# A change to a kernel

A Trainium2 kernel in raw Bass. Each change is traced through the code before it is run; then its result is given, and at the end why.

## The inputs

From the reference program:

~~~python
D_MODEL = 1024
BATCH = 1
SEQ = 256
DEPTH = 2
GRID_W = 64
CTX_LEN = 256
N_HEADS = D_MODEL // 128
HEAD_DIM = 64
V_DIM = 2 * HEAD_DIM
QK_WIDTH = N_HEADS * 2 * HEAD_DIM
V_WIDTH = N_HEADS * V_DIM
F_GROUPS = 4
F_WIDTH = D_MODEL // 2
F_GROUP_DIM = F_WIDTH // F_GROUPS
IN_WIDTH = 2 * QK_WIDTH + V_WIDTH + F_WIDTH
Q_BLOCK = 128
ROPE_THETA = 10000.0
ROPE_AXIS_DIM = HEAD_DIM // 2
ROPE_HALF = ROPE_AXIS_DIM // 2
ATTN_SCALE = HEAD_DIM ** -0.5
N_EXPERTS = 16
N_GROUPS = 4
EXPERTS_PER_GROUP = N_EXPERTS // N_GROUPS
TOP_K = 2
D_EXPERT = D_MODEL // 2
EPS = 1e-6
kernel_name = "hybrid_diffattn_fourier_groupmoe_dit"
_drawn_inputs = setup_inputs
def setup_inputs(seed: int = 0) -> dict:
    key = jax.random.key(seed)
    ks = jax.random.split(key, 24)
    f32 = jnp.float32
    L, D = DEPTH, D_MODEL
    nrm = lambda k, shape, s: jax.random.normal(k, shape, f32) * s
    return {
        "x": nrm(ks[0], (BATCH, SEQ, D), 1.0),
        "c": nrm(ks[1], (BATCH, D), 1.0),
        "ctx": nrm(ks[2], (BATCH, CTX_LEN, D), 1.0),
        "c_ctx": nrm(ks[3], (D,), 1.0),
        "w_ada": nrm(ks[4], (L, D, 6 * D), 0.5 * D ** -0.5),
        "b_ada": nrm(ks[5], (L, 6 * D), 0.02),
        "g_norm1": 1.0 + nrm(ks[6], (L, D), 0.02),
        "w_in": nrm(ks[7], (L, D, IN_WIDTH), D ** -0.5),
        "lam_qk": nrm(ks[8], (L, 4, HEAD_DIM), 0.1),
        "g_subln": 1.0 + nrm(ks[9], (L, V_DIM), 0.02),
        "w_attn_out": nrm(ks[10], (L, V_WIDTH, D), V_WIDTH ** -0.5),
        "w_four_out": nrm(ks[11], (L, F_WIDTH, D), F_WIDTH ** -0.5),
        "w_gate": nrm(ks[12], (L, D, 2 * D), D ** -0.5),
        "b_gate": nrm(ks[13], (L, 2 * D), 0.02),
        "w_out": nrm(ks[14], (L, D, D), D ** -0.5),
        "g_norm2": 1.0 + nrm(ks[15], (L, D), 0.02),
        "w_router": nrm(ks[16], (D, N_EXPERTS), D ** -0.5),
        "b_router": nrm(ks[17], (N_EXPERTS,), 0.01),
        "w_e_gate": nrm(ks[18], (L, N_EXPERTS, D, D_EXPERT), D ** -0.5),
        "w_e_up": nrm(ks[19], (L, N_EXPERTS, D, D_EXPERT), D ** -0.5),
        "w_e_down": nrm(ks[20], (L, N_EXPERTS, D_EXPERT, D), D_EXPERT ** -0.5),
        "g_final": 1.0 + nrm(ks[21], (D,), 0.02),
    }
def setup_inputs(seed=0):
    import zlib
    import numpy as np
    out = dict(_drawn_inputs(seed))
    spreads = {}
    factors = {'g_norm1': 4.028, 'lam_qk': 3.019, 'g_subln': 3.098, 'b_gate': 4.179, 'g_final': 2.75}
    for name, (base, spread) in spreads.items():
        noise = np.random.default_rng([zlib.crc32(name.encode()), seed]).standard_normal(out[name].shape)
        drawn = base * np.exp(spread * noise) if base else spread * noise
        out[name] = __import__('jax').numpy.asarray(drawn.astype(out[name].dtype))
    for name, factor in factors.items():
        out[name] = (out[name] * factor).astype(out[name].dtype)
    return out
~~~

## The kernel

This version passes the check below. Parts that the changes do not touch are left out, as marked.

~~~python
import math
from contextlib import ExitStack
import numpy as np
import concourse.bass as bass
from concourse import mybir
F32 = mybir.dt.float32
F32R = mybir.dt.float32r
I32 = mybir.dt.int32
U32 = mybir.dt.uint32
ACT = mybir.ActivationFunctionType
ALU = mybir.AluOpType
AX = mybir.AxisListType
P = 128
D = 1024
KT = D // P
T = 512
SEQ = 256
DEPTH = 2
# ... lines 19 to 22 left out
NE = 16
# ... lines 24 to 28 left out
CK = 2
CW = 512
RAW = 8
SPL = 4
AG = 6 * D // CW
# ... lines 34 to 37 left out
AB = 4
WS = 4
BANKS = 7
# ... lines 41 to 46 stand in the diff
V_ROWS = 105
C_ID, C_ONE, C_TRI = 0, 128, 256
C_RC, C_RS = 384, 640
# ... lines 50 to 56 left out
def constants():
# ... lines 58 to 64 left out
    axis, half, j = d // 32, (d % 32) // 16, d % 16
# ... lines 66 to 83 left out
    t[:, C_SLOT] = p % HC
    t[:, C_ROW2] = 2 * (p % HC) + p // HC
# ... lines 86 to 88 left out
            + [("V", 0), ("V", 1), ("GA", 0), ("GA", 1), ("WA", 0), ("WA", 1), ("WO", 0), ("WO", 1)])
def stream_of(layer):
# ... lines 91 to 99 stand in the diff
def build(nc, x, c, ctx_tok, c_ctx, w_ada, b_ada, g_norm1, w_in, lam_qk, g_subln, w_attn_out,
          w_four_out, w_gate, b_gate, w_out, g_norm2, w_router, b_router, w_e_gate, w_e_up,
# ... lines 102 to 110 left out
    def view(name, shape, dt, offset):
        return nc.alloc_sbuf_tensor_at(name, shape, dt, offset=offset)
    KB = 1024
# ... lines 114 to 118 left out
    rX, rH, rQ, rV, rG = place(16 * KB), place(32 * KB), place(32 * KB), place(16 * KB), place(32 * KB)
    X = view("x_feat", [P, KT, T], F32, rX)
# ... lines 121 to 125 left out
    O = view("o_tok", [P, 4, HEADS, P], F32, rH)
# ... lines 127 to 145 left out
    ytile = view("ytile", [P, 2, D], F32, rQ + 16 * KB)
    zrow = view("zrow", [P, D], F32, rQ + 28 * KB)
    ring16 = view("ring16", [P, 16, CK, CW], F32, o_raw)
    ring8 = view("ring8", [P, RING - 16, CK, CW], F32, rH)
    xT1 = view("xT1", [P, 2, KT, P], F32, rQ + 8 * KB)
    sg1 = view("sg1", [P, 2, DE // 2], F32, rQ + 16 * KB)
    he1 = view("he1", [P, 2, DE // 2], F32, rQ + 18 * KB)
    heT1 = view("heT1", [P, 2, 2, P], F32, rQ + 20 * KB)
# ... lines 154 to 160 stand in the diff
    ot32 = view("ot32", [P, 2, T], F32, rV)
    sg = view("sg", [P, DE], F32, rV)
# ... lines 163 to 166 left out
    G = view("g_four", [P, KT, T], F32, rG)
    GA = view("g_attn", [P, KT, T], F32, rG + 16 * KB)
    Y = view("dft_y", [P, 2, FG, 2, 2 * P], F32, rG + 16 * KB)
    rt = view("rope_t", [P, 2, SEQ], F32, rG + 16 * KB)
# ... lines 171 to 177 stand in the diff
    fhT = view("fhT", [P, KE, P], F32, rH + 6 * KB)
    y2 = view("y2", [P, 4, D], F32, rG + 16 * KB)
    ada_row = [view("ada_row_h", [P, AC], F32, rH + 30 * KB), view("ada_row_v", [P, AC], F32, rV + 8 * KB)]
    ada_row.append(ada_row[0])
    xT32 = view("xT32", [P, KT, P], F32, rG)
    def small(name, shape, dt=F32):
        return view(name, shape, dt, place(int(np.prod(shape[1:])) * 4))
    vrow = view("vrow", [P, P], F32, rV)
    vrow1 = view("vrow1", [P, P], F32, rV + KB)
    vec = [small(f"vec{i}", [P, V_ROWS]) for i in range(DEPTH)]
    mod = [small(f"mod{i}", [P, 48, 2]) for i in range(DEPTH)]
# ... lines 189 to 210 left out
    zss = small("zss", [P, 3, 2])
# ... lines 212 to 227 left out
    ta = passing("ta", [P, 4, NE])
    tb = passing("tb", [P, 4, NE])
    tm = passing("tm", [P, 4])
    oh1 = passing("oh1", [P, 4, NE])
    oh2 = passing("oh2", [P, 4, NE])
    asg = passing("asg", [P, 5, NE])
    w12 = passing("w12", [P, 2, 4])
    wsum = passing("wsum", [P, 4])
    gates = small("gates", [P, 2, 4])
# ... lines 237 to 239 left out
    mrank = view("mrank", [P, 4, NE], F32, rV + 12 * KB)
    start_f = passing("start_f", [P, NE])
# ... lines 242 to 247 stand in the diff
    row_of = small("row_of", [P, NE], U32)
    most_f = passing("most_f", [P, 1])
    past = passing("past", [P, NE])
    most = small("most", [P, 1], I32)
    ps = es.enter_context(nc.psum_tensor("ps", [P, 8, 512], F32))
    ROWS = 2 * T + 4 * P
    xkeep = nc.dram_tensor("xkeep", (P, KT * T), F32).ap()
    hbuf = nc.dram_tensor("hbuf", (T, D), F32).ap()
    hsort = nc.dram_tensor("hsort", (ROWS, D), F32).ap()
    ybuf = nc.dram_tensor("ybuf", (ROWS, D), F32).ap()
    yhalf = nc.dram_tensor("yhalf", (2 * ROWS, CW), F32).ap()
    yrows = [ybuf, yhalf.rearrange("(r q) n -> r (q n)", q=2)]
    def sem(name):
        return es.enter_context(nc.semaphore(name))
# ... lines 262 to 267 left out
    filled, pad_out = sem("filled"), sem("pad_out")
# ... lines 269 to 278 left out
    n_std, aff_ready, ids_done, ids_out = sem("n_std"), sem("aff_ready"), sem("ids_done"), sem("ids_out")
    lam_in, lam_s, lam_e = sem("lam_in"), sem("lam_s"), sem("lam_e")
    a_s, a_neg, a_exp, a_comb, a_tr, a_trc, a_pv, a_oc = (
        sem(f"a_{k}") for k in ("s", "neg", "exp", "comb", "tr", "trc", "pv", "oc"))
    o_ss, o_std, o_nrm, ot_h, ot_l, m_f, m_h, m_l = per_layer(
        "o_ss", "o_std", "o_nrm", "ot_h", "ot_l", "m_f", "m_h", "m_l")
    rt_asg, rt_loc, h_out, y_free, f_sort = per_layer("rt_asg", "rt_loc", "h_out", "y_free", "f_sort")
    e_out = [[sem(f"e_out_{i}_{j}") for j in range(2)] for i in range(DEPTH)]
    picked = sem("picked")
    e_in = [sem("e_in_a"), sem("e_in_b")]
    r_in = raw_in + [sem(f"r_in{k}") for k in range(RAW, RING)]
    r_used, l_t, l_c = sem("r_used"), sem("l_t"), sem("l_c")
    e_xt, e_xh, e_xl, e_sig, e_he, e_ht, e_hh, e_hl, e_ya, e_yd = (
        sem(f"e_{k}") for k in ("xt", "xh", "xl", "sig", "he", "ht", "hh", "hl", "ya", "yd"))
    u_in, u_t, u_xa, u_xb, u_sg, u_he, u_ht, u_hc, u_y = e_in, e_xt, e_xh, e_xl, e_sig, e_he, e_ht, e_hl, e_ya
# ... lines 294 to 301 stand in the diff
    tiles = [[0, 1, 2, 3], [2, 3]]
    items = [[(h, q) for h in range(HEADS) for q in tiles[i]] for i in range(DEPTH)]
    first_item = [0, len(items[0])]
    keys = lambda q: SEQ if q < 2 else T
    def w_chunk(w, k0, n0):
        return w[k0 * P:(k0 + CK) * P, n0:n0 + CW].rearrange("(k p) n -> p k n", p=P)
# ... lines 308 to 324 left out
    r_done = lambda kind, e: r_place[(kind, e, 3)] + 1
# ... lines 326 to 345 left out
    add_tile(("vec", 0), "dve")
# ... lines 347 to 350 left out
            add_tile(("vec", 1), "dve")
# ... lines 352 to 410 left out
        before = exp0[0] // WS if slot(n) < WS else 0
        v = 16 * (before + (n - exp0[0]) // RAW + 1)
        return v if it is None else v + it * (16 * (per // RAW))
    def load(sp, n, src, it=None, per=0):
# ... lines 415 to 421 left out
        for ch in range(4):
# ... lines 423 to 436 left out
    def split_hi(act, n, it=None, per=0):
# ... lines 438 to 440 left out
        act.activation(whi(n), raw[:, slot(n), :, :], ACT.Copy).then_inc(hi_ready, 1)
    def split_lo(dve, n, it=None, per=0):
        dve.wait_ge(hi_ready, scaled(n + 1, it, per))
        dve.tensor_tensor(wlo(n), raw[:, slot(n), :, :], whi(n).bitcast(F32), ALU.subtract).then_inc(lo_ready, 1)
    def product(pe, acc, sh, sl, mh, ml, first, last):
# ... lines 446 to 451 stand in the diff
        return ps[:, b0:b0 + nb, 0:4 * cap].rearrange("p b (k t) -> p b k t", k=4)
    def spread(ap, shape):
        return ap.to_broadcast(shape)
    def load_vectors(eng, i):
        rows = [(V_C, c[0], 8), (V_C + 8, c_ctx, 8), (V_BADA, b_ada[i], 48), (V_G1, g_norm1[i], 8),
                (V_G2, g_norm2[i], 8), (V_BG, b_gate[i], 16), (V_SUB, g_subln[i], 1), (V_GF, g_final, 8)]
        for r, src, k in rows:
            eng.dma_start((vrow, vrow1)[i][r:r + k, :], src.rearrange("(k p) -> k p", p=P)).then_inc(vec_in[i], 16)
    block = es.enter_context(nc.Block())
    @block.sync
    def _(sp):
        sp.dma_start(cst[:, 0:C_TRI], consts[:, 0:C_TRI]).then_inc(cst_in, 16)
        for s_, src in enumerate((ctx_tok, x)):
            sp.dma_start(tok0[:, 2 * s_:2 * s_ + 2, :], src[0].rearrange("(t p) n -> p t n", p=P)).then_inc(tok_in, 16)
        load_vectors(sp, 0)
        first4 = stream_of(0)[:WS]
        for n, (s, ch) in enumerate(first4):
            load(sp, n, chunk_of(0, s, ch))
        sp.dma_start(cst[:, C_TRI:], consts[:, C_TRI:]).then_inc(cst2_in, 16)
        for i in range(DEPTH):
# ... lines 472 to 476 left out
            def weights(n, w, e, it=None):
                for ch in range(4):
                    if w is w_e_down:
                        src = w[i, e, ch * P:(ch + 1) * P, :].rearrange("p (h n) -> p h n", h=2)
                    else:
                        src = w[i, e, CK * ch * P:CK * (ch + 1) * P, :].rearrange("(p k) n -> p k n", k=CK)
# ... lines 483 to 494 left out
            else:
                for n, (kind, e, ch) in enumerate(r_stream):
# ... lines 497 to 504 left out
                    if kind == "d":
                        src = w_e_down[i, e, ch * P:(ch + 1) * P, :].rearrange("p (h n) -> p h n", h=2)
                    else:
                        src = (w_e_gate if kind == "g" else w_e_up)[i, e, CK * ch * P:CK * (ch + 1) * P, :].rearrange(
# ... lines 509 to 512 left out
            nt = len(tiles[i])
# ... lines 514 to 537 left out
        sp.wait_ge(out_done, 32)
    @block.gpsimd
    def _(pool):
        pool.memset(cond[:, :, :], 0.0).then_inc(filled, 1)
        pool.memset(epst[:, :], EPS).then_inc(filled, 1)
        pool.memset(zrow[:, :], 0.0).then_inc(filled, 1)
        for b in range(5):
            load_ada(pool, b)
            if b == 0:
                load_vectors(pool, 1)
                pool.dma_start(lamv[:, :, :], lam_qk.rearrange("(a l) m d -> a (l m) d", a=1)
                               .to_broadcast([P, 4 * DEPTH, HD])).then_inc(lam_in, 16)
                pool.dma_start(wr[:, :, :], w_router.rearrange("(k p) n -> p k n", p=P)).then_inc(small_in, 16)
                pool.dma_start(brb[:, :], b_router.rearrange("(a n) -> a n", a=1).to_broadcast([P, NE])).then_inc(small_in, 16)
        pool.wait_ge(filled, 3)
        pool.wait_ge(n_lo, KT)
        for r in range(T // P, ROWS // P):
            pool.dma_start(hsort[r * P:(r + 1) * P, :], zrow[:, :]).then_inc(pad_out, 16)
        for i in range(DEPTH):
            if i == 0:
                for b in range(5, AG):
                    load_ada(pool, b)
            wait_all_emptied(pool, (i, "n1"))
            pool.wait_ge(roped[i], 1)
            pool.dma_start(xkeep, X[:, :, :].rearrange("p k t -> p (k t)")).then_inc(x_kept[i], 16)
# ... lines 563 to 567 left out
            pool.dma_start(X[:, :, :].rearrange("p k t -> p (k t)"), xkeep).then_inc(x_back[i], 16)
            cap = CAP[i]
            if i == 0:
                pool.sem_inc(y_free[i], 2)
                def fetch(e):
                    if e >= 2:
                        pool.wait_ge(e_xt, NE * i + e - 1)
                    pool.indirect_dma_start(xg[0:cap, e % 2, :], None, hbuf,
                                            bass.IndirectOffsetOnAxis(ap=ids[0:cap, e:e + 1], axis=0),
                                            bounds_check=T - 1, oob_is_err=False).then_inc(e_in[e % 2], 16)
                def store(e):
# ... lines 579 to 583 left out
                    pool.indirect_dma_start(ybuf, bass.IndirectOffsetOnAxis(ap=row_of[0:cap, e:e + 1], axis=0),
                                            ytile[0:cap, e % 2, :], None,
                                            bounds_check=ROWS - 1, oob_is_err=False).then_inc(e_out[i][e % 2], 16)
# ... lines 587 to 598 left out
            else:
                def fetch(p):
                    if p >= 2:
                        pool.wait_ge(u_t, NE + p - 1)
                    pool.indirect_dma_start(xg[:, p % 2, :], None, hbuf, bass.IndirectOffsetOnAxis(ap=ids[:, p:p + 1], axis=0),
                                            bounds_check=T - 1, oob_is_err=False).then_inc(u_in[p % 2], 16)
                def store(e):
                    pool.wait_ge(u_y, NE + e + 1)
                    pool.indirect_dma_start(yhalf, bass.IndirectOffsetOnAxis(ap=row_of[:, e:e + 1], axis=0),
                                            ytile1[:, e % 2, :], None,
                                            bounds_check=2 * ROWS - 1, oob_is_err=False).then_inc(e_out[i][e % 2], 16)
                pool.wait_ge(h_out[i], 16 * len(tiles[i]))
                wait_emptied(pool, (i, "ids", 0))
                fetch(0)
                fetch(1)
# ... lines 614 to 625 stand in the diff
                    pool.wait_ge(pad_out, 16 * (ROWS // P - T // P))
                for t in tiles[i]:
                    pool.dma_start(y1[:, t, :], hbuf[t * P:(t + 1) * P, :]).then_inc(f_sort[i], 16)
                pool.wait_ge(f_sort[i], 16 * len(tiles[i]))
                for s in range(2):
                    for t in tiles[i]:
                        pool.indirect_dma_start(hsort, bass.IndirectOffsetOnAxis(ap=loc[:, s, t:t + 1], axis=0),
                                                y1[:, t, :], None).then_inc(f_sort[i], 16)
# ... lines 634 to 643 stand in the diff
            take_tile(pe, ("vec", i))
            pe.wait_ge(vec_in[i], 16 * 8)
            pe.transpose(bank(("vec", i))[:, 0:V_ROWS], src[0:V_ROWS, :], ident[0:V_ROWS, 0:V_ROWS]).then_inc(tile_done, 1)
# ... lines 647 to 654 left out
        def ada_chunk(b, ch):
            layer, g = ADA_GROUPS[b]
            part = ada_part_of(b)
# ... lines 658 to 808 left out
        for i in range(DEPTH):
# ... lines 810 to 960 left out
            def turn_hidden1(e):
                pe.wait_ge(u_he, NE + e + 1)
                if e:
                    pe.wait_ge(u_hc, NE + e)
                for c_ in range(2):
                    m = pe.transpose(ps[:, 2, c_ * P:(c_ + 1) * P], he1[:, e % 2, c_ * P:(c_ + 1) * P], ident)
                m.then_inc(u_ht, 1)
            def down1(e):
                pe.wait_ge(u_hc, NE + e + 1)
                if e >= 2:
                    pe.wait_ge(u_y, NE + e - 1)
                for ch in range(4):
                    n = r_place[("d", e, ch)]
                    pe.wait_ge(r_in[n % RING], r_base(n) + 16 * (n // RING + 1))
                    for q in range(2):
                        m = pe.matmul(ps[HC * q:HC * (q + 1), 3 + e % 2, :],
                                      heT1[:, e % 2, ch % 2, HC * (ch // 2):HC * (ch // 2 + 1)], r_slot(n)[:, q, :],
                                      start=ch == 0, stop=ch == 3, skip_group_check=True)
                    m.then_inc(r_used, 1)
# ... lines 980 to 990 stand in the diff
                    into_hidden(nb + 8 * e, e, 0)
                    later_ids(1 + 2 * e)
# ... lines 993 to 1011 left out
                pe.wait_ge(e_yd, cb + NE)
            else:
# ... lines 1014 to 1034 stand in the diff
                    for k in range(KT):
                        m = pe.transpose(ps[:, 4 + k // 4, (k % 4) * P:(k % 4 + 1) * P], xg[:, 0, k * P:(k + 1) * P], ident)
                    m.then_inc(f_pe[i], 1)
                    pe.wait_ge(f_dve[i], r * 5 + 1)
# ... lines 1039 to 1043 left out
                    pe.wait_ge(f_dve[i], r * 5 + 3)
# ... lines 1045 to 1047 left out
                    pe.wait_ge(f_dve[i], r * 5 + 4)
# ... lines 1049 to 1066 left out
    def _(act):
# ... lines 1068 to 1084 left out
        def norm_apply(name, c0, scale, bias, split):
            o, os = KT * norms[name], KT * (norms[name] // 2)
            for k in range(KT):
# ... lines 1088 to 1091 left out
                dst = hf[:, k % 2] if split else h2T[:, k]
# ... lines 1093 to 1099 left out
        def empty_ada(part):
            act.wait_ge(ada_used, 4 * ADA_PARTS[part])
            act.activation(ada_row[part][:, :], ps[:, 7, 0:AC], ACT.Copy).then_inc(ada_rows, 1)
        def empty_step(i, s):
# ... lines 1104 to 1106 left out
            for t in range(4):
                key = (i, kind, s[1], t)
                b = 4 * s[1] + t
                if kind == "WA":
                    act.wait_ge(m_f[i], b + 1)
                    act.activation(Hhi[:, b, c0:T], G[:, b, c0:T], ACT.Copy).then_inc(m_h[i], 1)
                    continue
                wait_tile(act, key)
                if kind == "F":
                    m = act.activation(FT[:, t, c0:T], bank(key)[:, c0:T], ACT.Copy)
                elif kind == "QK":
                    cc = 0 if s[1] >= 2 else c0
                    if i == 0 and b == 0:
                        act.wait_ge(pad_out, 16 * (ROWS // P - T // P))
                    m = act.activation(QK[:, b, cc:T], bank(key)[:, cc:T], ACT.Copy)
                elif kind == "V":
                    m = act.activation(V[:, t, s[1] * CW:(s[1] + 1) * CW], bank(key)[:, :], ACT.Copy)
                else:
                    off = V_BG + (0 if kind == "GA" else 8) + b
                    if kind == "GA" and b == 0:
                        act.wait_ge(roped[i], 2 * HEADS)
                    m = act.activation((GA if kind == "GA" else G)[:, b, c0:T], bank(key)[:, c0:T], ACT.Sigmoid,
                                       bias=vec[i][:, off:off + 1])
                m.then_inc(free_act, 1)
        def attention(i):
# ... lines 1132 to 1134 left out
            for j in range(len(its) + 4):
                if j == len(its):
                    warm(ACT.Sqrt)
                if j < len(its):
# ... lines 1139 to 1142 left out
                    for m_ in range(2):
                        act.activation(E[:, b, m_, 0:keys(q)], ps[:, 2 * b + m_, 0:keys(q)], ACT.Exp,
                                       bias=aneg[:, b, m_:m_ + 1], scale=ATT_SCALE,
                                       accum_out=asum[:, b, m_:m_ + 1]).then_inc(a_exp, 1)
# ... lines 1147 to 1166 left out
            for h in range(HEADS):
# ... lines 1168 to 1171 left out
                act.activation(ot32[:, h % 2, col0[i]:T], bank(key)[:, col0[i]:T], ACT.Identity,
                               scale=gsub[:, 0:1]).then_inc(free_act, 1)
# ... lines 1174 to 1192 left out
        for ch in range(4):
# ... lines 1194 to 1199 left out
        for i in range(DEPTH):
# ... lines 1201 to 1228 left out
            t0, key = tiles[i][0], (i, "tk")
# ... lines 1230 to 1258 left out
            def hidden_hi(e):
                act.wait_ge(e_ht, cb + e + 1)
                act.activation(turned(hehi, cap), turned_ps(6, 1, cap), ACT.Copy).then_inc(e_hh, 1)
            def result(n, e, j, it=None):
                act.wait_ge(w_used, scaled(n, it, 24))
                act.wait_ge(y_free[i], e + 1)
                act.activation(ytile[0:cap, j, 0:CW], ps[0:cap, 2, :], ACT.Copy).then_inc(e_ya, 1)
            def tokens_a(p):
                act.wait_ge(u_t, NE + p + 1)
                if p >= 2:
                    act.wait_ge(r_used, r_done("u", 2 * p - 3))
                act.activation(xT1[:, p % 2, 0:4, :].rearrange("p k t -> p (k t)"), ps[:, 5, :], ACT.Copy).then_inc(u_xa, 1)
            def gated1(e):
                act.wait_ge(r_used, r_done("g", e))
# ... lines 1273 to 1283 stand in the diff
                act.wait_ge(h_out[i], 16 * len(tiles[i]))
                tokens_hi(0)
                splits(nb + 4, 4)
                act.wait_ge(rt_loc[i], 1)
# ... lines 1288 to 1310 left out
            else:
                tokens_a(0)
                for e in range(NE):
# ... lines 1314 to 1329 stand in the diff
                    act.wait_ge(f_pe[i], r * 4 + 2)
                    act.activation(fsg[:, :], ps[:, 0, :], ACT.Sigmoid).then_inc(f_act[i], 1)
# ... lines 1332 to 1342 stand in the diff
    def _(dve):
        chain = [0]
        def link(ins):
            chain[0] += 1
            ins.then_inc(dve_chain, 1)
            dve.wait_ge(dve_chain, chain[0])
        def stt(o, a, s, b, op0, op1):
            return dve.scalar_tensor_tensor(out=o, in0=a, scalar=s, in1=b, op0=op0, op1=op1)
# ... lines 1351 to 1366 left out
        def adaln(part, i, g0, g1, done):
# ... lines 1368 to 1371 left out
            for ct in range(2):
                for half in range(2):
                    sums = bank(key)[:, ct * P:(ct + 1) * P].rearrange("p (k h g s) -> p h g s k", k=2, h=2, s=2)
                    ins = dve.tensor_reduce(m.rearrange("p (g c) s -> p g c s", c=4)[:, :, 2 * half + ct, :],
# ... lines 1376 to 1379 left out
            ins = dve.tensor_tensor(m, m, spread(bias, [P, b1 - b0, 2]), ALU.add)
            for sc, blk, g in ((sc1[i], 8, V_G1), (sc2[i], 32, V_G2)):
                if b0 <= blk < b1:
                    link(ins)
                    ins = stt(sc[:, :, :], mod[i][:, blk:blk + 8, :], 1.0,
                              spread(vec[i][:, g:g + 8].unsqueeze(2), [P, KT, 2]), ALU.add, ALU.mult)
            ins.then_inc(done, 1)
        def empty_step(i, s, half=1):
# ... lines 1388 to 1417 left out
            elif kind == "WO":
                if s[1] == 0:
                    dve.wait_ge(small_in, 32)
                    for st in range(2):
                        ins = dve.tensor_tensor(wrs[:, :, st, :], wr[:, :, :], spread(sc2[i][:, :, st:st + 1], [P, KT, NE]), ALU.mult)
# ... lines 1423 to 1494 left out
        def route(i):
# ... lines 1496 to 1511 left out
            for m_, (a_, b_) in enumerate([(0, 1), (0, 2), (0, 3), (1, 2), (1, 3), (2, 3)]):
                ins = dve.tensor_tensor(v(pr)[:, :, :, m_], s4[:, :, :, a_], s4[:, :, :, b_], ALU.add)
# ... lines 1514 to 1534 left out
        def experts_tokens(i):
            t0, nt = tiles[i][0], len(tiles[i])
# ... lines 1537 to 1572 left out
        def places(i):
            t0, nt = tiles[i][0], len(tiles[i])
# ... lines 1575 to 1583 left out
            link(dve.tensor_tensor(v(pos), rank[:, t0:4, :], spread(start_f[:, :].unsqueeze(1), [P, nt, NE]), ALU.add))
            for s, oh in enumerate((oh1, oh2)):
                link(dve.tensor_tensor(v(ta), v(oh), v(pos), ALU.mult))
                link(dve.tensor_reduce(loc_f[:, s, t0:], v(ta), AX.X, ALU.add))
            slot_of = C_ROW if i == 0 else C_SLOT
            link(dve.tensor_scalar(past[:, :], count, cst[:, slot_of:slot_of + 1], 4.0 * FAR, ALU.is_le, ALU.mult))
            if i == 0:
                stt(row_of[:, :], start_f[:, :], cst[:, C_ROW:C_ROW + 1], past[:, :], ALU.add, ALU.add)
# ... lines 1592 to 1597 stand in the diff
        def empty_vectors(i):
            wait_tile(dve, ("vec", i))
            dve.tensor_copy(vec[i][:, :], bank(("vec", i))[:, 0:V_ROWS]).then_inc(free_dve, 1)
        for k in range(0, KT, 2):
            wait_tile(dve, ("x0", k))
            dve.tensor_copy(X[:, k, :], bank(("x0", k))).then_inc(free_dve, 1)
        empty_vectors(0)
        wait_emptied(dve, ("vec", 0))
        dve.wait_ge(cond_sig, 1)
        dve.wait_ge(filled, 3)
        dve.tensor_tensor(cond[:, :, C0:C0 + 2].rearrange("p k s -> p s k"), csig[:, :].rearrange("p (s k) -> p s k", s=2),
                          vec[0][:, V_C:V_C + 16].rearrange("p (s k) -> p s k", s=2), ALU.mult).then_inc(cond_ready, 1)
        norm_inverse("n1_0", 0)
        for ch in range(4):
# ... lines 1612 to 1621 left out
        for i in range(DEPTH):
# ... lines 1623 to 1665 left out
            def result(n, e, j, it=None):
                dve.wait_ge(w_used, scaled(n, it, 24))
                dve.wait_ge(y_free[i], e + 1)
                dve.tensor_copy(ytile[0:cap, j, CW:D], ps[0:cap, 3, :]).then_inc(e_yd, 1)
            def tokens_b(p):
                dve.wait_ge(u_t, NE + p + 1)
                if p >= 2:
                    dve.wait_ge(r_used, r_done("u", 2 * p - 3))
                dve.tensor_copy(xT1[:, p % 2, 4:8, :].rearrange("p k t -> p (k t)"), ps[:, 6, :]).then_inc(u_xb, 1)
            def hidden1(e):
                dve.wait_ge(r_used, r_done("u", e))
# ... lines 1677 to 1679 left out
                dve.tensor_tensor(he1[:, e % 2, :], ps[:, 1, 0:DE // 2], sg1[:, e % 2, :], ALU.mult).then_inc(u_he, 1)
            def hidden_copy(e):
                dve.wait_ge(u_ht, NE + e + 1)
# ... lines 1683 to 1688 stand in the diff
                later_picks(1)
                splits(nb + 6, 2)
# ... lines 1691 to 1719 left out
                result(n + 8, NE - 1, 1)
            else:
# ... lines 1722 to 1733 stand in the diff
                    dve.wait_ge(f_pe[i], r * 4 + 1)
                    dve.tensor_copy(xT32[:, :, :].rearrange("p k t -> p (k t)"),
                                    ps[:, 4:6, :].rearrange("p b n -> p (b n)")).then_inc(f_dve[i], 1)
                    dve.wait_ge(f_act[i], r + 1)
                    dve.tensor_tensor(fgu[:, :], ps[:, 0, :], fsg[:, :], ALU.mult).then_inc(f_dve[i], 1)
                    dve.wait_ge(f_dve[i], r * 5 + 2)
                    dve.tensor_tensor(fhe[:, :], ps[:, 1, :], fgu[:, :], ALU.mult).then_inc(f_dve[i], 1)
                    dve.wait_ge(f_pe[i], r * 4 + 3)
# ... lines 1742 to 1747 stand in the diff
                dve.wait_ge(y_in[t], 32 * (i + 1 if t >= 2 else 1))
                link(dve.tensor_scalar(y1[:, t, :], y1[:, t, :], gates[:, 0, t:t + 1], None, ALU.mult))
                stt(y2[:, t, :], y2[:, t, :], gates[:, 1, t:t + 1], y1[:, t, :], ALU.mult, ALU.add).then_inc(y_sum[i], 1)
            parts = [p for p in streams if p[0] >= col0[i]]
            for k in range(KT):
                key = (i, "yT", k)
                wait_tile(dve, key)
                for a_, b_, cd in parts:
# ... lines 1756 to 1772 stand in the diff
        "w_e_down", "g_final"]
def kernel(**inputs):
# ... lines 1775 to 1788 left out
~~~

## The check

Each version is built for the chip and then run in the instruction-level simulator with its race detector on. The run must end, and the outputs must be finite and agree with the reference within bounds. A version can fail by a data race, a semaphore race, a deadlock, NaN or inf, wrong values, a read of memory that it has not written, or a refusal by the build. The simulator fills memory that was never written with NaN and refuses most reads of bytes that still belong to an earlier tile.

## Change 1, to the kernel above

~~~diff
--- before.py
+++ after.py
@@ -41,6 +41,8 @@
 EXP_CHUNKS = 12
 CAP = (128, 64)
 HC = 64
+HELD = NE - 2
+ROWSTEPS = 10
 RING = 24
 FAR = 1024
 V_BADA, V_G1, V_G2, V_BG, V_SUB, V_GF, V_C = 0, 48, 56, 64, 80, 81, 89
@@ -91,9 +93,10 @@
     return [(s, ch) for s in steps_of(layer) for ch in range(4)]
 def expert_stream():
     order = [("g", 0), ("u", 0)]
-    for e in range(1, NE):
+    for e in range(1, NE - 1):
         order += [("g", e), ("u", e), ("d", e - 1)]
-    return [(k, e, ch) for k, e in order + [("d", NE - 1)] for ch in range(4)]
+    order += [("d", NE - 2), ("g", NE - 1), ("u", NE - 1), ("d", NE - 1)]
+    return [(k, e, ch) for k, e in order for ch in range(4)]
 ADA_GROUPS = [(0, g) for g in range(4)] + [(0, g) for g in range(4, AG)] + [(1, g) for g in range(AG)]
 ADA_PARTS = (4, AG, 2 * AG)
 ADA_AT = {3 * (b - 3): b for b in range(4, AG)}
@@ -154,7 +157,13 @@
     ytile1 = view("ytile1", [P, 2, CW], F32, rQ + 22 * KB)
     pick = view("pick", [P, 4, NE, P], F32R, rG)
     pick1 = view("pick1", [P, 4, NE, HC], F32R, rG)
+    pick1f = view("pick1_f", [P, 4, NE, HC], F32, rG)
     outt = view("outt", [P, 2, D], F32, rG)
+    y2L = view("y2_last", [P, 2, D], F32, rX)
+    y1L = view("y1_last", [P, 2, D], F32, rX + 8 * KB)
+    ga_half = view("ga_half", [P, CW], F32, rQ + 26 * KB)
+    put_back = view("put_back", [P, 2, 2, P], F32, rQ + 28 * KB)
+    weighed = view("weighed", [P, 2, 2, 2, HC], F32, rQ + 30 * KB)
     V = view("v_tok", [P, 4, D], F32, rV)
     FT = view("f_feat", [P, FG, T], F32, rV)
     osq = view("o_sq", [P, 4, P], F32, rH + 16 * KB)
@@ -171,7 +180,7 @@
     tok0 = view("tok0", [P, 4, D], F32, rG)
     y1 = view("y1", [P, 4, D], F32, rG)
     token_major = view("token_major", [P, 4, D], F32, rV)
-    zsq = view("z_sq", [P, 2, D], F32, rQ)
+    zsq = view("z_sq", [P, 2, D], F32, rQ + 8 * KB)
     fsg = view("fsg", [P, DE], F32, rH)
     fgu = view("fgu", [P, DE], F32, rH + 2 * KB)
     fhe = view("fhe", [P, DE], F32, rH + 4 * KB)
@@ -242,6 +251,7 @@
     pos = passing("pos", [P, 4, NE])
     loc_f = passing("loc_f", [P, 2, 4])
     loc = small("loc", [P, 2, 4], U32)
+    loc_held = small("loc_held", [P, 2, 2], U32)
     starts = small("starts", [P, NE], I32)
     tokr = small("tokr", [P, 4, 2], F32R)
     ids = small("ids", [P, NE], U32)
@@ -294,8 +304,8 @@
     f_go, f_in, f_dn, f_out, f_pe, f_act, f_dve = per_layer("f_go", "f_in", "f_dn", "f_out", "f_pe", "f_act", "f_dve")
     y_in = [sem(f"y_in{t}") for t in range(4)]
     y_sum = [sem(f"y_sum_{i}") for i in range(DEPTH)]
-    z_first, z_sum, z_ss, z_std, out_ready, out_done = (
-        sem(k) for k in ("z_first", "z_sum", "z_ss", "z_std", "out_ready", "out_done"))
+    z_first, z_put, z_sum, z_ss, z_std, out_ready, out_done = (
+        sem(k) for k in ("z_first", "z_put", "z_sum", "z_ss", "z_std", "out_ready", "out_done"))
     cs = lambda a, n: cst[:, a:a + n]
     ident, ones, tri = cs(C_ID, P), cs(C_ONE, P), cs(C_TRI, P)
     col0 = [0, SEQ]
@@ -446,6 +456,8 @@
         pe.matmul(acc, sh, mh, start=first, stop=False, skip_group_check=True)
         pe.matmul(acc, sh, ml, start=False, stop=False, skip_group_check=True)
         return pe.matmul(acc, sl, mh, start=False, stop=last, skip_group_check=True)
+    def last_bank(t):
+        return ps[:, 5:7, :] if t == 0 else ps[:, 3:8:4, :]
     def turned(t, cap):
         return t[:, :, :].rearrange("p (b k) t -> p b k t", k=4)[:, :, :, 0:cap]
     def turned_ps(b0, nb, cap):
@@ -614,12 +626,22 @@
                 wait_emptied(pool, (i, "ids", 3))
                 fetch(2)
                 pool.wait_ge(rt_loc[i], 1)
-                for e in range(NE):
+                for e in range(HELD):
+                    if e == HELD - 1:
+                        pool.wait_ge(l_c, ROWSTEPS - 1)
+                        pool.memset(y1L[:, :, :], 0.0).then_inc(filled, 1)
+                        pool.memset(y2L[:, :, :], 0.0).then_inc(filled, 1)
                     store(e)
                     if e % 2 == 0 and e // 2 + 3 < NE // 2:
                         fetch(e // 2 + 3)
                 for j in range(2):
-                    pool.wait_ge(e_out[i][j], 16 * (NE // 2))
+                    pool.wait_ge(e_out[i][j], 16 * (HELD // 2))
+                pool.wait_ge(filled, 5)
+                for t in tiles[i]:
+                    for s, dst in enumerate((y1L, y2L)):
+                        pool.indirect_dma_start(dst[:, t - 2, :], None, yrows[i][0:2 * P * len(tiles[i]), :],
+                                                bass.IndirectOffsetOnAxis(ap=loc_held[:, s, t - 2:t - 1], axis=0),
+                                                bounds_check=2 * P * len(tiles[i]) - 1, oob_is_err=False).then_inc(y_in[t], 16)
             over = pool.value_load(most[0:1, 0:1], min_val=0, max_val=T)
             with pool.If(over > CAP[i]):
                 if i == 0:
@@ -634,10 +656,17 @@
                 pool.wait_ge(f_sort[i], 48 * len(tiles[i]))
                 pool.sem_inc(f_go[i], 1)
                 pool.wait_ge(f_out[i], 16 * NE * len(tiles[i]))
-            for t in tiles[i]:
-                for s, dst in enumerate((y1, y2)):
-                    pool.indirect_dma_start(dst[:, t, :], None, yrows[i][0:2 * P * len(tiles[i]), :],
-                                            bass.IndirectOffsetOnAxis(ap=loc[:, s, t:t + 1], axis=0)).then_inc(y_in[t], 16)
+                if i:
+                    pool.wait_ge(z_first, 2)
+                    for t in tiles[i]:
+                        for s, dst in enumerate((y1L, y2L)):
+                            pool.indirect_dma_start(dst[:, t - 2, :], None, yrows[i][0:2 * P * len(tiles[i]), :],
+                                                    bass.IndirectOffsetOnAxis(ap=loc[:, s, t:t + 1], axis=0)).then_inc(y_in[t], 16)
+            if i == 0:
+                for t in tiles[i]:
+                    for s, dst in enumerate((y1, y2)):
+                        pool.indirect_dma_start(dst[:, t, :], None, yrows[i][0:2 * P * len(tiles[i]), :],
+                                                bass.IndirectOffsetOnAxis(ap=loc[:, s, t:t + 1], axis=0)).then_inc(y_in[t], 16)
     @block.tensor
     def _(pe):
         def turn_vectors(i, src):
@@ -980,11 +1009,34 @@
             def last_rows(k):
                 if k:
                     pe.wait_ge(l_c, k)
-                for f in range(4 * (k % 2), 4 * (k % 2) + 4):
-                    src = (X[:, f, SEQ:SEQ + P], X[:, f, SEQ + P:T], spread(mod[1][:, 40 + f, 0:1], [P, P]),
-                           spread(vec[0][:, V_GF + f:V_GF + f + 1], [P, P]))[k // 2]
-                    m = pe.transpose(ps[:, 7, (f % 4) * P:(f % 4 + 1) * P], src, ident)
+                if k == 0:
+                    for f in range(KT):
+                        h0 = HC * (f // 4)
+                        m = pe.matmul(ps[h0:h0 + HC, 7, (f % 4) * P:(f % 4 + 1) * P], spread(mod[1][:, 40 + f, 0:1], [P, HC]), ident,
+                                      start=True, stop=True, skip_group_check=True)
+                elif k == ROWSTEPS - 1:
+                    pe.wait_ge(rt_loc[i], 1)
+                    for t in range(2):
+                        for j in range(2):
+                            m = pe.transpose(ps[:, 7, (2 * t + j) * P:(2 * t + j + 1) * P],
+                                             weighed[:, t, j, :, :].rearrange("p c s -> p (c s)"), ident)
+                else:
+                    r = k - 1
+                    for f in range(4 * (r % 2), 4 * (r % 2) + 4):
+                        src = (X[:, f, SEQ:SEQ + P], X[:, f, SEQ + P:T], spread(mod[1][:, 40 + f, 0:1], [P, P]),
+                               spread(vec[0][:, V_GF + f:V_GF + f + 1], [P, P]))[r // 2]
+                        m = pe.transpose(ps[:, 7, (f % 4) * P:(f % 4 + 1) * P], src, ident)
                 m.then_inc(l_t, 1)
+            def put(e):
+                pe.wait_ge(u_y, NE + e + 1)
+                pe.wait_ge(l_c, ROWSTEPS)
+                for t in range(2):
+                    for q in range(2):
+                        m = pe.matmul(last_bank(t)[:, q, :], put_back[HC * q:HC * (q + 1), t, e - HELD, :],
+                                      ytile1[HC * q:HC * (q + 1), e % 2, :], start=e == HELD, stop=e == NE - 1,
+                                      skip_group_check=True)
+                    if e == NE - 1:
+                        m.then_inc(z_put, 1)
             if i == 0:
                 for e in range(2):
                     turn_tokens(e, e)
@@ -1014,21 +1066,30 @@
                 turn_pair(0)
                 for e in range(NE):
                     into_hidden1("g", e)
-                    if e:
+                    if e == NE - 1:
+                        put(HELD)
+                    elif e:
                         turn_hidden1(e - 1)
                     into_hidden1("u", e)
                     if e % 2 and e < NE - 1:
                         turn_pair((e + 1) // 2)
-                    if 2 <= e < 2 + KT:
-                        last_rows(e - 2)
-                    if e:
+                    if e == 0:
+                        last_rows(0)
+                    elif 2 <= e < ROWSTEPS + 1:
+                        last_rows(e - 1)
+                    if e == HELD:
+                        turn_hidden1(e)
+                    if 1 <= e <= HELD:
                         down1(e - 1)
+                    if e == HELD:
+                        down1(e)
                 turn_hidden1(NE - 1)
                 down1(NE - 1)
+                put(NE - 1)
             over = pe.value_load(most[0:1, 0:1], min_val=0, max_val=T)
             with pe.If(over > CAP[i]):
                 if i == DEPTH - 1:
-                    pe.wait_ge(l_c, KT)
+                    pe.wait_ge(l_c, ROWSTEPS)
                     pe.wait_ge(u_y, NE + NE)
                 with pe.Fori(0, NE * len(tiles[i])) as r:
                     pe.wait_ge(f_in[i], r * 48 + 48)
@@ -1273,11 +1334,6 @@
                 if e >= 2:
                     act.wait_ge(u_he, NE + e - 1)
                 act.activation(sg1[:, e % 2, :], ps[:, 0, 0:DE // 2], ACT.Silu).then_inc(u_sg, 1)
-            def result1(e):
-                act.wait_ge(r_used, r_done("d", e))
-                if e >= 2:
-                    act.wait_ge(e_out[i][e % 2], 16 * (e // 2))
-                act.activation(ytile1[:, e % 2, :], ps[:, 3 + e % 2, :], ACT.Copy).then_inc(u_y, 1)
             if i == 0:
                 act.wait_ge(w_used, nb)
                 splits(nb, 4)
@@ -1314,16 +1370,17 @@
                     gated1(e)
                     if e % 2 and e < NE - 1:
                         tokens_a((e + 1) // 2)
-                    if 2 <= e < 2 + KT:
-                        k = e - 2
+                    if e == 0 or 2 <= e < ROWSTEPS + 1:
+                        k = e - 1 if e else 0
                         if k == 0:
+                            dst = ga_half[:, :]
                             act.wait_ge(rt_loc[i], 1)
+                        elif k == ROWSTEPS - 1:
+                            dst = put_back[:, :, :, :].rearrange("p t j n -> p (t j n)")
+                        else:
+                            dst = token_major[:, (k - 1) // 2, ((k - 1) % 2) * CW:((k - 1) % 2 + 1) * CW]
                         act.wait_ge(l_t, k + 1)
-                        act.activation(token_major[:, k // 2, (k % 2) * CW:(k % 2 + 1) * CW], ps[:, 7, :],
-                                       ACT.Copy).then_inc(l_c, 1)
-                    if e:
-                        result1(e - 1)
-                result1(NE - 1)
+                        act.activation(dst, ps[:, 7, :], ACT.Copy).then_inc(l_c, 1)
             over = act.value_load(most[0:1, 0:1], min_val=0, max_val=T)
             with act.If(over > CAP[i]):
                 with act.Fori(0, NE * len(tiles[i])) as r:
@@ -1332,11 +1389,8 @@
                     act.wait_ge(f_dve[i], r * 5 + 5)
         warm(ACT.Sqrt)
         for t in range(2):
-            act.wait_ge(y_in[2 + t], 32 * DEPTH)
-            act.activation(y1[:, 2 + t, :], y1[:, 2 + t, :], ACT.Identity, scale=gates[:, 0, 2 + t:3 + t]).then_inc(z_first, 1)
-        for t in range(2):
             act.wait_ge(z_sum, t + 1)
-            act.activation(zsq[:, t, :], y2[:, 2 + t, :], ACT.Square, accum_out=zss[:, 0, t:t + 1]).then_inc(z_ss, 1)
+            act.activation(zsq[:, t, :], y1L[:, t, :], ACT.Square, accum_out=zss[:, 0, t:t + 1]).then_inc(z_ss, 1)
             act.wait_ge(z_ss, t + 1)
             act.activation(zss[:, 1, t:t + 1], zss[:, 0, t:t + 1], ACT.Sqrt, bias=epst[:, 0:1], scale=1.0 / D).then_inc(z_std, 1)
     @block.vector
@@ -1592,6 +1646,16 @@
             else:
                 link(stt(past[:, :], start_f[:, :], 2.0, past[:, :], ALU.mult, ALU.add))
                 dve.tensor_scalar(row_of[:, :], past[:, :], cst[:, C_ROW2:C_ROW2 + 1], None, ALU.add)
+            if i:
+                link(dve.tensor_scalar(w12[:, :, t0:], loc_f[:, :, t0:], start_f[:, HELD:HELD + 1], 4.0 * FAR, ALU.is_ge, ALU.mult))
+                dve.tensor_tensor(loc_held[:, :, :], loc_f[:, :, t0:], w12[:, :, t0:], ALU.add)
+                for s, (oh, part) in enumerate(((oh1, ta), (oh2, tb))):
+                    ins = dve.tensor_tensor(v(part), v(oh), spread(gates[:, s, t0:].unsqueeze(2), [P, nt, NE]), ALU.mult)
+                link(ins)
+                link(dve.tensor_tensor(v(ta), v(ta), v(tb), ALU.add))
+                for t in range(2):
+                    dve.tensor_tensor(weighed[:, t, :, :, :], spread(pick1f[:, 2 + t, HELD:, :].unsqueeze(2), [P, 2, 2, HC]),
+                                      spread(ta[:, 2 + t, HELD:].unsqueeze(2).unsqueeze(3), [P, 2, 2, HC]), ALU.mult)
             dve.tensor_copy(loc[:, :, t0:], loc_f[:, :, t0:])
             dve.tensor_copy(starts[:, :], start_f[:, :])
             dve.tensor_copy(most[:, :], most_f[:, :]).then_inc(rt_loc[i], 1)
@@ -1683,6 +1747,16 @@
                 if e >= 2:
                     dve.wait_ge(r_used, r_done("d", e - 2))
                 dve.tensor_copy(heT1[:, e % 2, :, :].rearrange("p c t -> p (c t)"), ps[:, 2, 0:2 * P]).then_inc(u_hc, 1)
+            def result1(e):
+                if e == 0:
+                    dve.wait_ge(l_c, 1)
+                dve.wait_ge(r_used, r_done("d", e))
+                if e >= 2:
+                    dve.wait_ge(e_out[i][e % 2], 16 * (e // 2))
+                dve.tensor_tensor(ytile1[:, e % 2, :], ps[:, 3 + e % 2, :], ga_half[:, :], ALU.mult).then_inc(u_y, 1)
+            def gathered(t):
+                link(stt(y1L[:, t, :], y1L[:, t, :], gates[:, 0, 2 + t:3 + t], token_major[:, t, :], ALU.mult, ALU.add))
+                stt(y1L[:, t, :], y2L[:, t, :], gates[:, 1, 2 + t:3 + t], y1L[:, t, :], ALU.mult, ALU.add).then_inc(z_first, 1)
             if i == 0:
                 tokens_lo(0)
                 splits(nb + 4, 2)
@@ -1722,12 +1796,23 @@
                 tokens_b(0)
                 places(i)
                 for e in range(NE):
-                    if e:
+                    if 1 <= e <= HELD:
                         hidden_copy(e - 1)
                     hidden1(e)
                     if e % 2 and e < NE - 1:
                         tokens_b((e + 1) // 2)
+                    if e == HELD:
+                        hidden_copy(e)
+                    if 1 <= e <= HELD:
+                        result1(e - 1)
+                    if e == HELD:
+                        result1(e)
+                        dve.wait_ge(y_in[2], 32 * DEPTH)
+                        gathered(0)
                 hidden_copy(NE - 1)
+                dve.wait_ge(y_in[3], 32 * DEPTH)
+                gathered(1)
+                result1(NE - 1)
             over = dve.value_load(most[0:1, 0:1], min_val=0, max_val=T)
             with dve.If(over > CAP[i]):
                 with dve.Fori(0, NE * len(tiles[i])) as r:
@@ -1742,6 +1827,15 @@
                     dve.tensor_copy(fhT[:, :, :].rearrange("p k t -> p (k t)"), ps[:, 6, :]).then_inc(f_dve[i], 1)
                     dve.wait_ge(f_pe[i], r * 4 + 4)
                     dve.tensor_copy(ytile[:, 0, :], ps[:, 2:4, :].rearrange("p b n -> p (b n)")).then_inc(f_dve[i], 1)
+                if i:
+                    dve.wait_ge(z_put, 2)
+                    for t in range(2):
+                        dve.wait_ge(y_in[2 + t], 32 * DEPTH + 32)
+                        ga_row = token_major[:, 2, :]
+                        dve.tensor_tensor(y1L[:, t, :], y1L[:, t, :], ga_row, ALU.mult)
+                        link(dve.tensor_tensor(y2L[:, t, :], y2L[:, t, :], ga_row, ALU.mult))
+                        gathered(t)
+                        link(dve.memset(last_bank(t), 0.0))
             if i == DEPTH - 1:
                 continue
             for t in tiles[i]:
@@ -1756,17 +1850,15 @@
                     m = stt(X[:, k, a_:b_], bank(key)[:, a_:b_], mod[i][:, 40 + k, cd:cd + 1], X[:, k, a_:b_],
                             ALU.mult, ALU.add)
                 m.then_inc(free_dve, 1)
-        dve.wait_ge(l_c, KT)
+        dve.wait_ge(z_first, 2)
         for t in range(2):
-            z = y2[:, 2 + t, :]
-            dve.wait_ge(z_first, t + 1)
-            link(stt(z, z, gates[:, 1, 2 + t:3 + t], y1[:, 2 + t, :], ALU.mult, ALU.add))
-            link(dve.tensor_tensor(z, z, token_major[:, 2, :], ALU.mult))
-            dve.tensor_tensor(z, z, token_major[:, t, :], ALU.add).then_inc(z_sum, 1)
+            z = y1L[:, t, :].rearrange("p (q n) -> p q n", q=2)
+            dve.wait_ge(z_put, t + 1)
+            dve.tensor_tensor(z, last_bank(t), z, ALU.add).then_inc(z_sum, 1)
         for t in range(2):
             dve.wait_ge(z_std, t + 1)
             link(dve.reciprocal(zss[:, 2, t:t + 1], zss[:, 1, t:t + 1]))
-            stt(outt[:, t, :], y2[:, 2 + t, :], zss[:, 2, t:t + 1], token_major[:, 3, :], ALU.mult, ALU.mult).then_inc(out_ready, 1)
+            stt(outt[:, t, :], y1L[:, t, :], zss[:, 2, t:t + 1], token_major[:, 3, :], ALU.mult, ALU.mult).then_inc(out_ready, 1)
     es.close()
 _INS = ["x", "c", "ctx", "c_ctx", "w_ada", "b_ada", "g_norm1", "w_in", "lam_qk", "g_subln", "w_attn_out",
         "w_four_out", "w_gate", "b_gate", "w_out", "g_norm2", "w_router", "b_router", "w_e_gate", "w_e_up",
~~~

### Trace

1. Inventory in diff order.
 - Constants: `HELD`=14, `ROWSTEPS`=10.
 - `expert_stream`: d14 now precedes g15.
 - Views: `pick1f` (rG); `y2L`/`y1L` (rX, 8 KB each); `ga_half` (rQ+26K), `put_back` (+28K), `weighed` (+30K); `zsq` moves to rQ+8K.
 - `loc_held`, 16 bytes. Semaphore `z_put`. `last_bank`: banks 5,6 or 3,7.
 - Pool: 14 stores, two memsets on `filled`, masked gathers on `y_in`; fallback gathers again.
 - PE: `last_rows` with 10 steps, `put`, new expert order.
 - ACT: `result1` and the `z_first` scaling leave; destinations by k.
 - DVE: `places` adds the mask and weights; `result1`, `gathered`, new tail.

2. Do the rQ views collide? `xT1` 8–16K, `sg1` 16–18K, `he1` 18–20K, `heT1` 20–22K, `ytile1` 22–26K. `ga_half` is 512·4 = 2 KB, 26–28K. `put_back` is 2·2·128·4 = 2 KB, 28–30K. `weighed` is 2·2·2·64·4 = 2 KB, 30–32K. They are disjoint and fill 8–32K of the 32 KB. `zrow` (28–32K) is only a source of layer 0's padding, and ACT waits on `pad_out` before layer 0's QK writes.

3. Does the new stream match PE's use? Stream tail: g14,u14,d13,d14,g15,u15,d15. At e=14 PE runs g14, `turn_hidden1(13)`, u14, `last_rows` none, `turn_hidden1(14)`, `down1(13)`, `down1(14)`. At e=15: g15, `put(14)`, u15, then `turn_hidden1(15)`, `down1(15)`, `put(15)`. The two orders are the same.

4. Step counts. PE and ACT both run k=0 at e=0 and k=e-1 for e=2..10, so k=1..9; ten increments each of `l_t` and `l_c`. PE waits `l_c`≥k, ACT waits `l_t`≥k+1. Fallback waits `ROWSTEPS`=10, which is reached.

5. Step k=0 contents. Eight matmuls with a [128,64] broadcast of `mod[1][:,40+f]` against identity write bank 7 partitions 0–63 for f<4, 64–127 for f≥4, columns (f%4)·128. All 128×512 are covered. `ytile1` partitions 64q+s hold half q, since `down1` writes `ps[HC * q:HC * (q + 1), ...]`. So `ga_half` scales the right features. Each start=True clears bits, not data, by the Trainium skill's PSUM page, so the four blocks survive. Steps r=0..7 reproduce the former `token_major` rows.

6. DVE/PE cycle at the tail? DVE e=14: `hidden_copy(13)`, `hidden1(14)`, `hidden_copy(14)`, `result1(13)`, `result1(14)`, wait `y_in[2]`≥64. PE's `turn_hidden1(14)` needs `u_he`≥31 and `u_hc`≥30, both earlier on DVE. `down1(14)` needs `u_y`≥29, result1(12), given at e=13. `result1(14)` needs `e_out[0]`≥112: seven even stores 0..12. Pool needs `u_y`≥30 for store 13, plus `l_c`≥9, produced by ACT at e=9. Then `e_out` ≥112 both ways, and the gathers run without help from DVE. DVE e=15 needs u15 after `put(14)`, whose `u_y`≥31 is incremented before the `y_in[2]` wait. `result1(15)` needs `e_out[1]`≥112: odd 1..13, seven. Every wait has a producer ahead of it.

7. ACT loses `result1` and its `e_out` waits. `ytile1` now has DVE as writer with the same wait, plus stores or `put` as readers. For experts 14 and 15 the slots' prior readers are stores 12 and 13, waited for as just counted. Bank reuse: `down1` waits `u_y`, now given by DVE.

8. Do `put`'s banks clash? put(14) writes 5,6,3,7. Bank 3 held down1(14): `u_y`≥31 follows its read. Bank 7's last ACT read is k=9: `l_c`≥10. Banks 5,6 held `turn_pair(7)` at e=13; `tokens_b(7)` precedes `result1(14)` on DVE. `tokens_a(7)` on ACT must precede products using `xT1`; that wait in `into_hidden1` is left out, but `hidden1(14)` depends on `gated1(14)`, which follows it on ACT. down1(15) uses bank 4. Row tiles: q=0 uses partitions 0–63 into banks 5 and 3, q=1 uses 64–127 into 6 and 7, so no bank is shared between row tiles, the hazard the Trainium skill's PSUM page describes. Start at 14, stop at 15; nothing clears those bits between.

9. Is `put_back` the right matrix? `weighed[:, t, j]` broadcasts slots over c=2; its transpose has partition c·64+s and column token. The lhsT slice of 64q rows gives [slot, token], rhs `ytile1` [slot, 512]: output token × half q. Weight is `oh1*gates0+oh2*gates1` at expert 14+j. Shapes [P,2,1,64] and [P,2,1,1] broadcast to [P,2,2,64]. The writer of `pick1` is left out; its shape keeps all 16 experts. `rt_loc` follows `weighed` on DVE, and PE waits for it.

10. Mask. `loc_held` = loc + 4096 where loc ≥ start_f[14]; bound 511, so held rows are skipped and the zeros of the memsets remain. Non-held rows lie below start[14] and are stored when no expert exceeds 64. Past 64, slots above capacity would be gathered unwritten before the fallback. Mean load is 512/16 = 32; the printed lines cannot settle the maximum, a residual risk.

11. Memsets over X: its last reads by `last_rows` are r=0..3, `l_c`≥5, under the wait of 9. `filled`: 3+2=5, waited before the DMAs. Is `token_major` ready for `gathered`? DVE itself waits only `l_c`≥1, but `y_in[2]` comes after Pool's `l_c`≥9, covering k≤8. That ordering is transitive and sound.

12. `y_in`: layer 0 gives 32, layer 1 another 32, full sum 64 awaited. The fallback adds 32 only after `z_first`≥2, met by both main-path `gathered` calls, and DVE waits 96. No wait can be met early.

13. Final sum: `z_put` rises per t after the q=1 matmul; matmuls complete in order, so t+1 covers that t's banks. One PSUM input, one SBUF input. `zsq` overwrites `xT1` after `z_sum`, past the last product. y1L = residual + gathered + held, then norm: the same value as before.

14. Link discipline in `places`: `w12` linked before `loc_held`; `ta`, `tb` linked before their sum, the sum linked before `weighed`. `gates` is written in lines left out; nothing after `places` in the loop writes it.

15. Weighing. The riskiest new access is `put(14)` into banks 3,5,6,7, closed by `u_y` and `l_c` = 10; next is the early gather, closed by the mask and `e_out` = 112. Unproven are an overflow of capacity and the left-out lines. The forecast is that the version passes.

Verdict before the run: it passes the check (chance of passing: 80 in 100).

### Result

The version read memory that it had not written, or went out of bounds.

~~~text
RuntimeError: Attempt to read data for sbuf tensor pick1_f_90 (id: 47) accessed memory that's potentially conflicting with
  - pick1_89 (line 115, 
~~~

## Trying a fix

The message says that a read through `pick1_f_90`, id 47, may conflict with `pick1_89`. "line 115" stands in the entry for `pick1_89`, and the text is cut after it. Change 1 adds `pick1f` as a second SBUF tensor at `rG`, with the shape [P, 4, 16, 64] and the 16 KB that `pick1` already covers. No printed line writes `pick1f`; the selection bytes are likely written through `pick1` in left-out lines. `places` then reads `pick1f[:, 2 + t, HELD:, :]` into `weighed`, so the bytes still belong to the other tensor. The repair must read `pick1` itself as F32, as `split_lo` does with `whi(n).bitcast(F32)`. Writing through `pick1f` would move the conflict to the F32R users. The other new views, `y1L`, `y2L`, `ga_half`, `put_back` and `weighed`, are written and read under one name.

~~~diff
--- before.py
+++ after.py
@@ -158,5 +158,4 @@
     pick = view("pick", [P, 4, NE, P], F32R, rG)
     pick1 = view("pick1", [P, 4, NE, HC], F32R, rG)
-    pick1f = view("pick1_f", [P, 4, NE, HC], F32, rG)
     outt = view("outt", [P, 2, D], F32, rG)
     y2L = view("y2_last", [P, 2, D], F32, rX)
@@ -1655,5 +1654,5 @@
                 link(dve.tensor_tensor(v(ta), v(ta), v(tb), ALU.add))
                 for t in range(2):
-                    dve.tensor_tensor(weighed[:, t, :, :, :], spread(pick1f[:, 2 + t, HELD:, :].unsqueeze(2), [P, 2, 2, HC]),
+                    dve.tensor_tensor(weighed[:, t, :, :, :], spread(pick1[:, 2 + t, HELD:, :].bitcast(F32).unsqueeze(2), [P, 2, 2, HC]),
                                       spread(ta[:, 2 + t, HELD:].unsqueeze(2).unsqueeze(3), [P, 2, 2, HC]), ALU.mult)
             dve.tensor_copy(loc[:, :, t0:], loc_f[:, :, t0:])
~~~

The read now names `pick1`, the tensor reported as holding the bytes, and both dtypes have four bytes, so the shape, address and 0/1 values stay the same. No space, semaphore or count changes. The run stopped in `places`, so the held gathers, `put` and the new tail may still hide a second fault. An expert with more than 64 tokens and the left-out writer of `pick1` are the other risks. Chance of passing: 80 in 100.

The patched version deadlocked.

~~~text
DeadlockException: Deadlock detected!
simulate(): machine quiescent with 8 timeline(s) still parked — deadlock:
  Core 0: DVE waits for an instruction of its own.
  The program has branches, so an instruction said to be still to come may never run.
  Core 0: DVE is stuck at I-13133 (TensorScalarPtr, kernel.py:1403): dve_chain (Sem122) is 371 and must be >= 377. DVE I-13135 (Reciprocal, kernel.py:1859) would add 1, but comes 1 instruction after this wait, on the same engine.
  Core 0: PE is stuck at I-13148 (EventSemaphore): barrier_Pool_Activation_PE_DVE_SP_release (Sem97) is 0 and must be >= 1. PL I-13155 (EventSemaphore) would add 4, but comes 1 instruction after I-13154, where PL is stuck.
[cut]
~~~

### A second try, on top of the first

The run shows that the first fault is gone: the `pick1` read passes, and a fault that it hid now shows. DVE is stuck at I-13133, a `TensorScalarPtr`, with `dve_chain` at 371 against 377; the cut message gives PE's barrier wait as a further one. `link` raises `chain[0]` while the program is built, but change 1 calls it inside `dve.If(over > CAP[i])`. There, two tiles each make three calls: the `y2L` product, the one in `gathered` and the `memset`. That is six, and 377 - 371 = 6. With the branch skipped, the next linked instruction, the first tail `reciprocal`, brings only 371. The branch needs a count of its own, valid either way. `f_dve[1]` serves: the loop before leaves it at 5 * 16 * 2 = 160, and nothing after the branch waits on it.

~~~diff
--- before.py
+++ after.py
@@ -1754,6 +1754,6 @@
                     dve.wait_ge(e_out[i][e % 2], 16 * (e // 2))
                 dve.tensor_tensor(ytile1[:, e % 2, :], ps[:, 3 + e % 2, :], ga_half[:, :], ALU.mult).then_inc(u_y, 1)
-            def gathered(t):
-                link(stt(y1L[:, t, :], y1L[:, t, :], gates[:, 0, 2 + t:3 + t], token_major[:, t, :], ALU.mult, ALU.add))
+            def gathered(t, join=link):
+                join(stt(y1L[:, t, :], y1L[:, t, :], gates[:, 0, 2 + t:3 + t], token_major[:, t, :], ALU.mult, ALU.add))
                 stt(y1L[:, t, :], y2L[:, t, :], gates[:, 1, 2 + t:3 + t], y1L[:, t, :], ALU.mult, ALU.add).then_inc(z_first, 1)
             if i == 0:
@@ -1828,4 +1828,9 @@
                     dve.tensor_copy(ytile[:, 0, :], ps[:, 2:4, :].rearrange("p b n -> p (b n)")).then_inc(f_dve[i], 1)
                 if i:
+                    over_steps = [5 * NE * len(tiles[i])]
+                    def link_over(ins):
+                        over_steps[0] += 1
+                        ins.then_inc(f_dve[i], 1)
+                        dve.wait_ge(f_dve[i], over_steps[0])
                     dve.wait_ge(z_put, 2)
                     for t in range(2):
@@ -1833,7 +1838,7 @@
                         ga_row = token_major[:, 2, :]
                         dve.tensor_tensor(y1L[:, t, :], y1L[:, t, :], ga_row, ALU.mult)
-                        link(dve.tensor_tensor(y2L[:, t, :], y2L[:, t, :], ga_row, ALU.mult))
-                        gathered(t)
-                        link(dve.memset(last_bank(t), 0.0))
+                        link_over(dve.tensor_tensor(y2L[:, t, :], y2L[:, t, :], ga_row, ALU.mult))
+                        gathered(t, link_over)
+                        link_over(dve.memset(last_bank(t), 0.0))
             if i == DEPTH - 1:
                 continue
~~~

With no conditional call of `link` left, the tail waits for 371 when the branch is skipped. When it is taken, its six steps wait for 161 to 166 on `f_dve[1]`, after the loop's 160 increments, and other engines' loop waits stay below that. No semaphore or space is added. The main path reached the tail, so the remaining risk is the last store, the race detector's verdict and the numbers. Chance of passing: 86 in 100.

The patched version passed the check.

The run confirms both patches together: the check passes, with the values within bounds; the patched version was not run on a chip. The second patch cures the hang and gives up no part of the change. The deadlock count shows the branch skipped, so on these inputs its six steps on `f_dve[1]` ran in no passing run. That nothing later waits on that semaphore rests partly on left-out lines.

## Why change 1 failed

The rule that decides the first fault is the check's statement that the simulator refuses most reads of bytes that still belong to an earlier tile, the read through `pick1f` among them. Before the change no second tensor with the name `pick1f` existed, so that refusal could not arise. The first patch adds no wait before the read and repairs no ordering. A chip would not be harmed by this fault, since both names reach the same 4-byte words.

The second fault has its own rule: a count kept in Python rises when the program is built, while a semaphore rises only when its instruction runs. So no wait that also runs when a runtime `If` is skipped may count an increment from inside that `If`, unless the other path supplies it too. Before the change, the printed lines of the `dve.If` body waited on `f_pe`, `f_act` and `f_dve` and called no `link`. This one would hang a chip too whenever the branch is skipped (not run on a chip).

The trace in hindsight. Step 9 missed the first fault. Its sentence "The writer of `pick1` is left out; its shape keeps all 16 experts" speaks of `pick1`, but the read goes through `pick1f`, and the step never asked who writes bytes under the new name. Step 2 summed only the rQ views and skipped rG. The two `view` lines and the stated ownership rule showed the refusal.

Step 6's "Every wait has a producer ahead of it" also misses the second fault, and step 14 looks at `link` only in `places`. The calls inside `with dve.If(over > CAP[i])` needed the same question with the branch skipped. Step 10's "Mean load is 512/16 = 32", against a capacity of 64, made that case a likely one, though it did not settle the maximum. The patched version counts those steps on `f_dve[i]`, inside the branch.

To carry over. When a change adds a second view over live bytes, check that they are written under that view's own name before its first read, or bitcast the owning tensor. When a helper that counts increments in Python is called inside a runtime `If`, check the waits after the branch for the case where it is skipped.
